# A change to a kernel

A Trainium2 kernel in raw Bass. Each change is traced through the code before it is run; then its result is given, and at the end why.

## The inputs

From the reference program:

~~~python
D_MODEL = 2048
BATCH = 1
SEQ = 512
DEPTH = 1
DEC_BATCH = 8
DEC_SEQ = 8
PAST_LEN = 2048
PAGE_SIZE = 128
A_WINDOWS = (128, 512, 2048)
A_DILATIONS = (1, 4, 16)
A_GROUPS = 3
A_HEADS = 8
A_HEAD_DIM = 128
A_WIDTH = A_HEADS * A_HEAD_DIM
A_QBLOCK = 128
ATT_SCALE = A_HEAD_DIM ** -0.5
SSM_D_INNER = D_MODEL
SSM_HEAD_DIM = 64
SSM_HEADS = SSM_D_INNER // SSM_HEAD_DIM
SSM_GROUPS = 8
SSM_D_STATE = 128
SSM_CONV_W = 4
SSM_CHUNK = 128
SSM_CONV_DIM = SSM_D_INNER + 2 * SSM_GROUPS * SSM_D_STATE
QKV_WIDTH = A_GROUPS * A_WIDTH
IN_SPLITS = (QKV_WIDTH, QKV_WIDTH, QKV_WIDTH, A_WIDTH, SSM_D_INNER, SSM_CONV_DIM, SSM_HEADS, D_MODEL, D_MODEL)
IN_WIDTH = sum(IN_SPLITS)
NORM_EPS = 1e-6
kernel_name = "hybrid_dilated_attn_ssd_step"
_drawn_inputs = setup_inputs
def setup_inputs(seed: int = 0) -> dict:
    key = jax.random.key(seed)
    ks = jax.random.split(key, 24)
    f32 = jnp.float32
    def nrm(k, shape, s):
        return jax.random.normal(k, shape, f32) * s
    wb = [min(w, PAST_LEN) for w in A_WINDOWS]
    kv_shape = lambda n: (DEPTH, DEC_BATCH, n, 2, A_HEADS, A_HEAD_DIM)
    dt0 = jnp.exp(jax.random.uniform(ks[15], (DEPTH, SSM_HEADS), f32, np.log(1e-3), np.log(1e-1)))
    return {
        "x_prompt": nrm(ks[0], (BATCH, SEQ, D_MODEL), 1.0),
        "x_sample": nrm(ks[1], (DEC_BATCH, DEC_SEQ, D_MODEL), 1.0),
        "cache_a_w128": nrm(ks[2], kv_shape(wb[0]), 1.0),
        "cache_a_w512": nrm(ks[3], kv_shape(wb[1]), 1.0),
        "cache_a_w2048": nrm(ks[4], kv_shape(wb[2]), 1.0),
        "state_conv": nrm(ks[5], (DEPTH, DEC_BATCH, SSM_CONV_W - 1, SSM_CONV_DIM), 1.0),
        "state_ssm": nrm(ks[6], (DEPTH, DEC_BATCH, SSM_HEADS, SSM_HEAD_DIM, SSM_D_STATE), 0.1),
        "c_prompt": nrm(ks[7], (BATCH, D_MODEL), 1.0),
        "c_sample": nrm(ks[8], (DEC_BATCH, D_MODEL), 1.0),
        "w_ada": nrm(ks[9], (DEPTH, D_MODEL, 3 * D_MODEL), 0.2 * D_MODEL ** -0.5),
        "b_ada": nrm(ks[10], (DEPTH, 3 * D_MODEL), 0.01),
        "g_pre": 1.0 + nrm(ks[11], (DEPTH, D_MODEL), 0.05),
        "g_post": 1.0 + nrm(ks[12], (DEPTH, D_MODEL), 0.05),
        "w_in": nrm(ks[13], (DEPTH, D_MODEL, IN_WIDTH), D_MODEL ** -0.5),
        "conv_w": nrm(ks[14], (DEPTH, SSM_CONV_W, SSM_CONV_DIM), SSM_CONV_W ** -0.5),
        "conv_b": nrm(ks[16], (DEPTH, SSM_CONV_DIM), 0.01),
        "dt_bias": dt0 + jnp.log(-jnp.expm1(-dt0)),
        "a_log": jnp.log(jax.random.uniform(ks[17], (DEPTH, SSM_HEADS), f32, 1.0, 16.0)),
        "d_skip": 1.0 + nrm(ks[18], (DEPTH, SSM_HEADS), 0.05),
        "g_ssm": 1.0 + nrm(ks[19], (DEPTH, SSM_D_INNER), 0.05),
        "w_o_a": nrm(ks[20], (DEPTH, A_WIDTH, D_MODEL), A_WIDTH ** -0.5),
        "w_o_b": nrm(ks[21], (DEPTH, SSM_D_INNER, D_MODEL), SSM_D_INNER ** -0.5),
        "w_o": nrm(ks[22], (DEPTH, D_MODEL, D_MODEL), D_MODEL ** -0.5),
    }
def setup_inputs(seed=0):
    import zlib
    import numpy as np
    out = dict(_drawn_inputs(seed))
    spreads = {}
    factors = {'g_post': 8.0, 'conv_b': 3.402, 'd_skip': 8.0, 'g_ssm': 8.0, 'w_o_a': 4.46}
    for name, (base, spread) in spreads.items():
        noise = np.random.default_rng([zlib.crc32(name.encode()), seed]).standard_normal(out[name].shape)
        drawn = base * np.exp(spread * noise) if base else spread * noise
        out[name] = __import__('jax').numpy.asarray(drawn.astype(out[name].dtype))
    for name, factor in factors.items():
        out[name] = (out[name] * factor).astype(out[name].dtype)
    return out
~~~

## The kernel

This version passes the check below. Parts that the changes do not touch are left out, as marked.

~~~python
from contextlib import ExitStack
import concourse.bass as bass
from concourse import mybir
F32 = mybir.dt.float32
F32R = mybir.dt.float32r
ACT = mybir.ActivationFunctionType
ALU = mybir.AluOpType
AX = mybir.AxisListType.X
ds = bass.ds
P = 128
D = 2048
KT = D // P
SEQ = 512
NB = 8
NT = 8
SAMP = NB * NT
TOK = SEQ + SAMP
NSEQ = 1 + NB
GROUPS = ((128, 1), (512, 4), (2048, 16))
H = 8
E = 128
AW = H * E
QKV = 3 * AW
COL_K, COL_V, COL_ZA = QKV, 2 * QKV, 3 * QKV
COL_ZB = COL_ZA + AW
COL_XBC = COL_ZB + D
CONV = D + 2 * 8 * 128
COL_DT = COL_XBC + CONV
SH = 32
COL_R = COL_DT + SH
INW = COL_R + 2 * D
CW = 4
SG = 8
HALF = TOK // 2
BC = 256
EPS = 1e-6
SCALE = float(E) ** -0.5
MASK0 = SEQ + 3
SETS = [(2, c, (c,)) for c in range(8)] + [(1, c, (c, c + 4)) for c in range(4)] + [(0, 0, tuple(range(8)))]
NSETS = len(SETS)
def shape_constants():
    import numpy as np
    neg = np.float32(-1e30)
    i = np.arange(P)
    prompt = np.zeros((P, MASK0 + 2 * P), np.float32)
    lag = 4 * i[:, None] + 3 - np.arange(MASK0)[None, :]
    prompt[:, :MASK0] = np.where((lag >= 0) & (lag <= 128), 0, neg)
    dist = i[:, None] - i[None, :]
    prompt[:, MASK0:MASK0 + P] = np.where(dist >= 0, 0, neg)
    prompt[:, MASK0 + P:] = np.where((dist >= 0) & (dist % 4 == 0), 0, neg)
    b, t = np.arange(SAMP) // NT, np.arange(SAMP) % NT
    dec = np.zeros((2, NT, 3, 12), np.float32)
    for g, (_, d) in enumerate(GROUPS):
        for q in range(NT):
            dec[0, q, g, 0:8] = np.where(np.arange(8) >= q // d, 0, neg)
            for half in range(2):
                lag = q - (4 * half + np.arange(4))
                dec[half, q, g, 8:12] = np.where((lag >= 0) & (lag % d == 0), 0, neg)
    dec = np.repeat(dec.reshape(2, 1, -1), P // 2, axis=1).reshape(P, -1)
    causal = (i[:, None] <= i[None, :]).astype(np.float32)
    block = ((b[:, None] == b[None, :]) & (t[:, None] <= t[None, :])).astype(np.float32)
    owner = (b[:, None] == np.arange(NB)[None, :]).astype(np.float32)
    seg = np.ones((SH, TOK), np.float32)
    seg[:, 0:SEQ:P] = 0
    seg[:, SEQ:TOK:NT] = 0
    return {"seg": seg, "ident": np.eye(P, dtype=np.float32), "mask_prompt": prompt, "mask_dec": dec,
            "causal": causal, "block": block, "owner": owner}
class Mem:
    def __init__(self, nc, ctx):
        self.nc, self.ctx = nc, ctx
        self.sems = []
    def sb(self, name, shape, dt=F32):
        return self.ctx.enter_context(self.nc.sbuf_tensor(name, shape, dt))
    def ps(self, name, shape=(P, 512)):
        return self.ctx.enter_context(self.nc.psum_tensor(name, list(shape), F32))
    def sem(self, name):
        if not self.sems:
            self.ctx.callback(self.nc.all_engine_barrier)
            self.ctx.callback(lambda: self.nc.clear_and_free_semaphores(self.sems))
        self.sems.append(self.nc.alloc_semaphore(name=name))
        return self.sems[-1]
    def prime(self, sems):
        engines = (self.nc.sync, self.nc.gpsimd, self.nc.scalar, self.nc.tensor, self.nc.vector)
        for i, sem in enumerate(sems):
            engines[i % len(engines)].sem_inc(sem, 1)
        self.nc.all_engine_barrier()
HEADS0 = 3 * H
BLOCK0 = HEADS0 + 7 * H + 31
UNITS = ([("q", g, h) for g in (2, 1, 0) for h in range(H)]
         + [(kind, g, h) for h in range(H) for kind, g in
            (("k", 0), ("k", 1), ("k", 2), ("v", 0), ("v", 1), ("v", 2), ("z", 0))]
         + [("r", 0, n) for n in range(30)] + [("t", 0, 0)])
for _g in range(SG):
    UNITS += [("x", _g, j) for j in range(4)]
    UNITS += [("s", _g - 1, j) for j in range(2)] if _g else [("r", 0, 30), ("r", 0, 31)]
UNITS += [("s", SG - 1, j) for j in range(2)]
NU1 = len(UNITS)
A0, B0, O0 = NU1, NU1 + KT, NU1 + 2 * KT
UNITS += [(kind, 0, n) for kind in "ABO" for n in range(KT)]
NU = len(UNITS)
KINDS = [kind for kind, _, _ in UNITS]
UNIT = {unit: u for u, unit in enumerate(UNITS)}
NADA = 2 * KT
NGATE = KT
KA = AW // P
STREAM = []
for _u in range(NU):
    STREAM.append(("u", _u))
    if 1 <= _u <= NGATE:
        STREAM.append(("g", _u - 1))
ADA_SLOT = [n if n < NADA - 4 else n + 1 for n in range(NADA)]
SLOT_OF = {entry: NADA + i if i else NADA - 4 for i, entry in enumerate(STREAM)}
ENTRY = {s: entry for entry, s in SLOT_OF.items()}
ENTRY.update({s: ("a", n) for n, s in enumerate(ADA_SLOT)})
SLOT, BEFORE, LOADS = [], [], []
_next = [0, 0]
for _s in range(NADA + len(STREAM)):
    _kind, _n = ENTRY[_s]
    _few = _kind == "u" and BLOCK0 <= _n < A0 + 4
    if _few:
        _slot = _next[1] % 2
        _next[1] += 1
    else:
        _slot = _next[0] % 3
        _next[0] += 1
    _before = [i for i in range(_s) if SLOT[i] == _slot]
    SLOT.append(_slot)
    BEFORE.append(_before[-1] if _before else None)
    LOADS.append(len(_before) + 1)
SLOT_THIRD = min(_s for _s in range(SLOT_OF["u", BLOCK0], len(SLOT)) if SLOT[_s] == 2)
THIRD_LAST = max(_s for _s in range(SLOT_OF["u", BLOCK0]) if SLOT[_s] == 2)
def conv_tile(g, q):
    return (2 * g + q, 2 * g + q, 2 * SG + g, 3 * SG + g)[q]
def unit_cols(u):
    kind, g, n = UNITS[u]
    if kind in "qkv":
        return "qkv".index(kind) * QKV + g * AW + n * E, P
    if kind == "z":
        return COL_ZA + n * E, P
    if kind == "s":
        return COL_ZB + (2 * g + n) * P, P
    if kind == "x":
        return COL_XBC + conv_tile(g, n) * P, P
    if kind == "t":
        return COL_DT, SH
    if kind == "r":
        return COL_R + n * P, P
    return n * P, P
STORED = [kind in "qkzrA" for kind in KINDS]
STORES = [[sum(1 for v in range(u + 1) if v % 2 == c and STORED[v]) for u in range(NU)] for c in range(2)]
EVACS = [sum(1 for v in range(u + 1) if KINDS[v] not in "AB") for u in range(NU)]
HEAD_ROWS = [u for u, kind in enumerate(KINDS) if kind in "kv"]
LAST_ROWS = [u for u, kind in enumerate(KINDS) if kind in "qkv"]
HEAD_DMAS = [{"k": 1, "v": 2}.get(kind, 0) for kind in KINDS]
LAST_DMAS = [{"q": 1, "k": 2, "v": 2}.get(kind, 0) for kind in KINDS]
HEAD_OUT = [16 * sum(HEAD_DMAS[:u + 1]) for u in range(NU)]
LAST_OUT = [16 * sum(LAST_DMAS[:u + 1]) for u in range(NU)]
DCHUNKS = [(s, c) for s in range(NSETS) for c in range(4)]
GRAINS = [(i, t) for i, (s, c) in enumerate(DCHUNKS) for t in SETS[s][2]]
FIRST = [min(n for n, (i, _) in enumerate(GRAINS) if i == j) for j in range(len(DCHUNKS))]
NGR = len(GRAINS)
NCH = len(DCHUNKS)
ATT0 = 61
KEYS0 = 20
def grain_half(n):
    return n * 16 // 17
SOFT0 = KEYS0 + grain_half(NGR) + 1
VALS0 = SOFT0 + 4
NEWS0 = VALS0 + grain_half(NGR) + 1
NEWV0 = NEWS0 + 11
FOLD0 = NEWV0 + 9
SORDER = [(4, SEQ, SAMP)] + [(c, c * P, P) for c in range(4)]
BASE = [2 * (UNIT["x", g, 3] + 1) for g in range(SG)]
LAST_O = 21
SPLIT_OA, SPLIT_Y, SPLIT_M = KT, KT + KA, 2 * KT + KA
def ssm_steps(half):
    found = []
    for g in range(SG):
        o = half - BASE[g]
        if g == SG - 1 and o > 8:
            o = 8 + (o - 8) // 2 if o % 2 == 0 else -1
        if 0 <= o <= LAST_O:
            found.append((g, o))
    return found
def phase_all(nc, A, S):
    with ExitStack() as ctx:
        m = Mem(nc, ctx)
        ident, vec = m.sb("ident_sb", [P, P]), m.sb("vec", [P, 240])
        act = m.sb("act", [P, 2 * KT, TOK], F32R)
        raw = m.sb("w_raw", [P, 3, KT, P])
        wh = m.sb("w_hi", [P, 2, KT, P], F32R)
        wl = m.sb("w_lo", [P, 2, KT, P], F32R)
        ev = m.sb("ev", [P, 2, TOK])
        fold = m.sb("fold", [P, SAMP])
        small = m.sb("small", [P, 40])
        causal, ones = m.sb("causal_sb", [P, P]), m.sb("ones_m", [P, P])
        side = m.sb("side", [P, 18432])
        acc = [m.ps(f"acc{i}", (P, 2, 512)) for i in range(2)]
        ps_t, ps_w, ps_s = m.ps("ps_t"), m.ps("ps_w"), m.ps("ps_s", (P, 1024))
# ... lines 200 to 204 left out
        def y_high(k):
            return act[:, KT + k if k < KA else k - KA, :]
        def y_low(k):
            return act[:, KT + KA + k if k < KA else k, :]
        def y_raw(k):
            return y_low(k).bitcast(F32) if k < KA else yraw[:, k - KA, :]
        def operand(u, k, sl):
            kind = KINDS[u]
            if kind == "A":
                return oH[:, k, sl], oL[:, k, sl]
            if kind == "B":
                return y_high(k)[:, sl], y_low(k)[:, sl]
            return hH[:, k, sl], hL[:, k, sl]
        def depth(u):
            return KA if KINDS[u] == "A" else KT
# ... lines 220 to 292 left out
        def h0(g, j):
            buf = (xa_free if g == SG - 1 else spare)[:, 0:1024] if j else side[:, 6912:7936]
            return buf.rearrange("p (b n) -> p b n", b=NB)
        def hT_buf(g, k):
            return k % 3 if g == SG - 1 else (4 * g + k) % 3
        def hT_loads(g, k):
            return sum(1 for gg in range(g + 1) for kk in range(4) if (gg, kk) <= (g, k) and hT_buf(gg, kk) == hT_buf(g, k))
        def h0T(g, k):
            i = hT_buf(g, k)
            return (xa_free if g == SG - 1 else spare)[:, 512 + 512 * i:1024 + 512 * i] if i else side[:, 7936:8448]
        X, Y, Z = (ps_t, ps_w), ps_s[:, 0:512], ps_s[:, 512:1024]
# ... lines 304 to 311 left out
        def sems(*names):
            return [m.sem(n) for n in names]
# ... lines 314 to 347 left out
        STEPS = 4 * H * 5
        def step_of(half):
            j = half - ATT0
            return (j // 20, j % 20 // 5, j % 5) if 0 <= j < STEPS else None
        def back_of(half):
            j = half - ATT0
            return ((j - 5) // 20, (j - 5) % 20 // 5) if 5 <= j <= STEPS + 4 and j % 5 == 1 else None
        def after(eng, sem, n):
            if n > 0:
                eng.wait_ge(sem, n)
        def out_bank(v, t):
            if v % 2 == 0:
                return ps_s[0:P if t < 4 else SAMP, t * P:(t + 1) * P]
            return ps_t[:, t * P:(t + 1) * P] if t < 4 else ps_w[0:SAMP, 0:P]
        def free_bank(eng, u):
            if KINDS[u] == "A":
                eng.wait_ge(ma_d, u - A0 + 1)
            elif KINDS[u] == "B":
                eng.wait_ge(mr_d, 2 * (u - B0) + 1)
            else:
                eng.wait_ge(evac, EVACS[u])
        @block.sync
        def _(sp):
            def slot_free(s):
# ... lines 372 to 375 left out
                if kind == "u":
                    sp.wait_ge(lo, n + 1)
                    if KINDS[n] == "A":
                        sp.wait_ge(ma_d, n - A0 + 1)
                    if s == SLOT_THIRD:
                        sp.wait_ge(yt, 5 * (SG - 1))
# ... lines 382 to 416 left out
            def gate_weights(n):
                s = SLOT_OF["g", n]
                slot_free(s)
                sp.dma_start(raw[:, SLOT[s], :, :].rearrange("p k n -> p (k n)"), A["w_ada_t"][2 * KT + n]).then_inc(w_in[SLOT[s]], 16)
            def query_rows(gi, a):
                for half in range(2):
                    sp.dma_start(qd[half * 64:half * 64 + 64, a, :, :].rearrange("p t e -> p (t e)"),
                                 S["rows"][0, :, gi].rearrange("p t e -> p (t e)")).then_inc(q_in[a], 16)
            def key_chunk(j):
                if j >= 2:
                    sp.wait_ge(d_mul, FIRST[j - 1])
                s, c = DCHUNKS[j]
                sp.dma_start(kd[:, j % 2, :], A["keys_t"][s, c]).then_inc(d_in[j % 2], 16)
            def new_rows(w, a, sem):
                for half in range(2):
                    sp.dma_start(kd[half * 64:half * 64 + 64, a, 0:1536].rearrange("p (g t e) -> p g t e", g=3, e=E),
                                 S["rows"][w, :, :, 4 * half:4 * half + 4, :]).then_inc(sem, 16)
            def new_queries(gi, a):
                for half in range(2):
                    sp.dma_start(qn[half * 64:half * 64 + 64, a, :, :].rearrange("p t e -> p (t e)"),
                                 S["rows"][0, :, gi].rearrange("p t e -> p (t e)")).then_inc(nq_in, 16)
            def value_chunk(j):
                if j >= 2:
                    sp.wait_ge(d_mul, NGR + FIRST[j - 1])
                s, c = DCHUNKS[j]
                sp.dma_start(kd[:, j % 2, :], A["vals_t"][s, c]).then_inc(d_in[j % 2], 16)
# ... lines 443 to 517 left out
            def dt_loads(half):
                if half == 2 * BLOCK0 + 2:
                    sp.wait_ge(at_g, 4 * H)
                    sp.dma_start(seg, A["seg"]).then_inc(const_in, 16)
# ... lines 522 to 525 left out
                    with nc.allow_non_contiguous_dma(reason="one value a descriptor, once"):
                        for hh in range(2):
                            sp.dma_start(dsk[64 * hh:64 * hh + 64, :], A["d_skip"][0:1, hh:SH:2].to_broadcast((64, KT))).then_inc(const_in, 16)
                if half == 2 * BLOCK0 + 8:
                    sp.wait_ge(dt_d, 5)
                    sp.dma_start(S["csT"], csv).then_inc(cs_out, 16)
            def state_rows(g):
                after(sp, ev_s, 16 * g)
                if g == 0:
                    sp.wait_ge(at_g, 4 * H)
                sp.dma_start(stc.rearrange("p q b k -> p (q b k)"), A["state_conv_t"][g]).then_inc(st_in, 16)
            def log_decays(g, i):
                _, t0, n = SORDER[i]
                after(sp, d4, 7 * g + (0, 0, 3, 4, 5)[i])
                after(sp, el, 4 * g + (0, 0, 1, 1, 2)[i])
                sp.dma_start(csr2[:, i % 2, :, 0:n], S["csT"][4 * g:4 * g + 4, t0:t0 + n].unsqueeze(0).to_broadcast((P, 4, n))).then_inc(csr_in[i % 2], 16)
            def spare_free(g, i):
                if g == 0 and i:
                    sp.wait_ge(lo, ENTRY[THIRD_LAST][1] + 1)
                if g == SG - 1 and i:
                    sp.wait_ge(a_lo, SPLIT_OA + 4)
            def carried(g, k):
                older = [(gg, kk) for gg in range(g + 1) for kk in range(4) if (gg, kk) < (g, k) and hT_buf(gg, kk) == hT_buf(g, k)]
                if older:
                    sp.wait_ge(yt, 5 * older[-1][0] + older[-1][1] + 1)
                spare_free(g, hT_buf(g, k))
                sp.dma_start(h0T(g, k), A["state_t"][g, k]).then_inc(hT_in[hT_buf(g, k)], 16)
            def old_states(g, j):
                after(sp, s_out, 16 * (2 * g + j - 1))
                spare_free(g, j)
                sp.dma_start(h0(g, j), A["state_ssm"][0, :, 4 * g + 2 * j:4 * g + 2 * j + 2].rearrange("b h p n -> (h p) b n")).then_inc(h0_in[j], 16)
            def new_states(g, j):
                sp.wait_ge(sn_a, 4 * g + 2 * j + 2)
                sp.dma_start(A["s_ssm"][0, :, 4 * g + 2 * j:4 * g + 2 * j + 2].rearrange("b h p n -> (h p) b n"), h0(g, j)).then_inc(s_out, 16)
            def ssm_loads(g, o):
                if g == 0 and o == 0:
                    sp.wait_ge(cs_out, 16)
                    sp.wait_ge(os_out, 16)
                if o in (1, 3, 6, 8, 10):
                    log_decays(g, (1, 3, 6, 8, 10).index(o))
                if o == 3:
                    sp.wait_ge(sel_c, g + 1)
                    for dst, rows in ((A["p_conv"][0].rearrange("b k c -> (b k) c"), slice(0, 3)),
                                      (A["s_conv"][0].rearrange("b k c -> (b k) c"), slice(3, 27))):
                        for q, n in ((0, 2), (2, 1), (3, 1)):
                            c0 = conv_tile(g, q) * P
                            sp.dma_start(dst[:, c0:c0 + n * P], selr[rows, q * P:(q + n) * P]).then_inc(conv_out, 16)
                if o in (3, 5, 7, 9):
                    carried(g, o // 2 - 1)
                if o == 4:
                    old_states(g, 0)
                if o == 8:
                    old_states(g, 1)
                if o == 12:
                    new_states(g, 0)
                if o == 18:
                    new_states(g, 1)
                if o == 18:
                    sp.wait_ge(st_c, g + 1)
                    for j in range(2):
                        sp.dma_start(A["p_ssm"][0, 0, 4 * g + 2 * j:4 * g + 2 * j + 2].rearrange("h p n -> (h p) n"), Sout[:, j, :]).then_inc(p_out, 16)
                if o == 21:
                    sp.wait_ge(yn, 2 * g + 2)
                    sp.dma_start(S["ynT"][2 * g * P:(2 * g + 2) * P, :].rearrange("(j p) t -> p j t", p=P), ysq).then_inc(y_out, 16)
            def y_rows(k):
                sp.wait_ge(y_out, 16 * (k // 2 + 1))
                sp.wait_ge(a_in[k % 4], 16 * (k // 4 + 2))
                sp.dma_start(y_raw(k), S["ynT"][k * P:(k + 1) * P, :]).then_inc(a_in[k % 4], 16)
            def out_loads(half):
                if half == 2 * A0 - 4:
                    sp.wait_ge(oa_out, 16 * H)
                    sp.wait_ge(os_out, 16)
                    sp.wait_ge(yd, 10 * (SG - 1))
                    for k in range(4):
                        sp.dma_start(xa2[:, 0, k, :], S["oaT"][k * P:(k + 1) * P, :]).then_inc(a_in[k], 16)
                if half == 2 * A0 - 3:
                    sp.wait_ge(used, A0)
                    for k in range(4, KA):
                        sp.wait_ge(a_in[k % 4], 16)
                        sp.dma_start(oL[:, k, :].bitcast(F32), S["oaT"][k * P:(k + 1) * P, :]).then_inc(a_in[k % 4], 16)
                for k in range(KA):
                    if half == 2 * A0 + 2 + 2 * k:
                        y_rows(k)
                if half == BASE[SG - 1] + 34:
                    sp.wait_ge(s_out, 32 * SG)
                    sp.wait_ge(p_out, 32 * SG)
                    sp.wait_ge(yd, 10 * SG)
                    sp.wait_ge(yr, 2 * SG)
                    for k in range(KA, KT):
                        y_rows(k)
                for n in range(KT):
                    if half == 2 * (B0 + n) - 1:
                        sp.wait_ge(used, B0)
                        sp.wait_ge(stored[(A0 + n) % 2], 16 * STORES[(A0 + n) % 2][A0 + n])
                        sp.wait_ge(yn, 2 * SG)
                        after(sp, mr_d, 2 * (n - 2) + 1)
                        sp.dma_start(mix[:, n, :], S["maT"][n * P:(n + 1) * P, :]).then_inc(mr_in[n % 2], 16)
                        sp.dma_start(rbs[:, n % KA, :], S["projT"][COL_R + D + n * P:COL_R + D + (n + 1) * P, :]).then_inc(mr_in[n % 2], 16)
                if half == 2 * O0 + 1:
                    sp.wait_ge(a_lo, SPLIT_M + KT)
                    sp.wait_ge(gate_out, 16)
                    sp.dma_start(gpost, A["g_post"][0:1, :].to_broadcast((P, D))).then_inc(fin_in, 16)
                    sp.dma_start(gateP, S["gate"][0:1, :].to_broadcast((P, D))).then_inc(fin_in, 16)
                    for b in range(NB):
                        sp.dma_start(gateS[b * NT:(b + 1) * NT, :], S["gate"][b + 1:b + 2, :].to_broadcast((NT, D))).then_inc(fin_in, 16)
            def seen(u):
                lag = 8 if u < BLOCK0 else 6 if u < A0 + 2 else 2 if u < A0 + 4 else 4
                return max(0, 2 * min(u, NGATE + 2) - 4, 2 * u - lag)
            for u in range(NU + 4):
                if 0 < u < NU:
                    weights(u)
                if 1 <= u <= NGATE:
                    gate_weights(u - 1)
                if u == 1:
                    sp.wait_ge(h_t, KT)
                    sp.wait_ge(c_act, 1)
                    sp.dma_start(bgate, A["b_ada"][0:1, 2 * D:3 * D].to_broadcast((NSEQ, D))).then_inc(const_in, 16)
                    sp.dma_start(mprompt, A["mask_prompt"]).then_inc(const_in, 16)
                for half in range(seen(u), seen(u + 1)):
                    if half == 2 * NGATE + 6:
                        sp.wait_ge(gate_d, NGATE)
                        sp.dma_start(S["gate"], grow).then_inc(gate_out, 16)
                    decode_loads(half)
                    attention_loads(half)
                    dt_loads(half)
                    for g in range(SG):
                        if half == 2 * UNIT["x", g, 0]:
                            state_rows(g)
                    for g, o in ssm_steps(half):
                        ssm_loads(g, o)
                    out_loads(half)
            sp.wait_ge(gg_d, 2)
            sp.dma_start(xT[3], A["x_prompt"][0, 3 * P:4 * P, :]).then_inc(c_in, 16)
            sp.dma_start(xT[4][0:SAMP, :], A["x_sample"].rearrange("b t d -> (b t) d")).then_inc(c_in, 16)
            sp.wait_ge(lo, NU)
            for t in range(3):
                sp.dma_start(xT[t], A["x_prompt"][0, t * P:(t + 1) * P, :]).then_inc(x_in, 16)
            for t in (0, 1, 2, 4, 3):
                if t < 4:
                    sp.wait_ge(f_d, t + 1)
                    sp.dma_start(A["y_prompt"][0, t * P:(t + 1) * P, :], outs[t]).then_inc(f_out, 16)
                else:
                    sp.wait_ge(f_p, 1)
                    sp.dma_start(A["y_sample"].rearrange("b t d -> (b t) d"), outs[4][0:SAMP, :]).then_inc(f_out, 16)
            sp.wait_ge(f_out, 5 * 16)
            sp.wait_ge(conv_out, SG * 6 * 16)
            sp.wait_ge(s_out, SG * 32)
            sp.wait_ge(p_out, SG * 32)
        @block.gpsimd
        def _(pool):
            nc.gpsimd.memset(eps, EPS).then_inc(pool_set, 1)
            nc.gpsimd.memset(ones[:, :], 1.0).then_inc(pool_set, 1)
            pieces = [(gi, row, n, b) for b in range(NB) for gi, row, n in
                      [(2, 204 * i, 204) for i in range(10)] + [(1, 168 * i, 168) for i in range(3)] + [(0, 0, 120)]]
            def copy(gi, row, n, b):
                src = cache[gi][b:b + 1, NT + row:NT + row + n, :, :, :].rearrange("b s k h e -> (b s k h e)")
                dst = newbuf[gi][b:b + 1, row:row + n, :, :, :].rearrange("b s k h e -> (b s k h e)")
                pool.dma_start(dst.rearrange("(q x) -> q x", q=16), src.rearrange("(q x) -> q x", q=16)).then_inc(copied, 16)
            def ssm(g, o):
                if o == 4:
                    pool.wait_ge(bt, 5 * g + 1)
                    after(pool, sn_t, 4 * g)
                    if g == 0:
                        pool.wait_ge(const_in, 176)
                    nc.gpsimd.tensor_tensor(Bm, Bt[0:SAMP, 0, :].unsqueeze(1).broadcast_to((SAMP, NB, P)),
                                            owner.unsqueeze(2).broadcast_to((SAMP, NB, P)), ALU.mult).then_inc(bm, 1)
                    pool.wait_ge(bm, g + 1)
                if o in (6, 12):
                    j = o // 12
                    pool.wait_ge(el, 4 * g + 1)
                    pool.wait_ge(h0_in[j], 16 * (g + 1))
                    for hh in range(2):
                        rows = slice(64 * hh, 64 * hh + 64)
                        nc.gpsimd.tensor_tensor(h0(g, j)[rows, :, :], h0(g, j)[rows, :, :],
                                                ElS[rows, 2 * j + hh, NT - 1:SAMP:NT].unsqueeze(2).broadcast_to((64, NB, P)),
                                                ALU.mult).then_inc(sn_m, 1)
                    pool.wait_ge(sn_m, 4 * g + 2 * j + 2)
            def weights_low(u):
                cols = unit_cols(u)[1]
                s, kt = SLOT_OF["u", u], depth(u)
                pool.wait_ge(hi, u + 1)
                if u >= 2:
                    pool.wait_ge(used, u - 1)
                nc.gpsimd.tensor_tensor(wl[:, u % 2, 0:kt, 0:cols], raw[:, SLOT[s], 0:kt, 0:cols],
                                        wh[:, u % 2, 0:kt, 0:cols].bitcast(F32), ALU.subtract).then_inc(lo, 1)
            sent = 0
            weights_low(0)
            for u in range(NU):
                if u + 1 < NU:
                    weights_low(u + 1)
                if 1 <= u < 11 or 85 <= u < A0 or B0 <= u:
                    if sent < len(pieces):
                        copy(*pieces[sent])
# ... lines 719 to 730 left out
        def _(act_e):
# ... lines 732 to 747 left out
            def split_h(k):
                act_e.wait_ge(h_f, k + 1)
                nc.scalar.activation(hH[:, k, :], hF[:, k % 2, :], ACT.Copy).then_inc(a_hi, 1)
            def high(u):
                s, cols, kt = SLOT_OF["u", u], unit_cols(u)[1], depth(u)
                act_e.wait_ge(w_in[SLOT[s]], 16 * (LOADS[s]))
                if u >= 2:
                    act_e.wait_ge(used, u - 1)
                nc.scalar.activation(wh[:, u % 2, 0:kt, 0:cols], raw[:, SLOT[s], 0:kt, 0:cols], ACT.Copy).then_inc(hi, 1)
# ... lines 757 to 769 left out
            def store_samples(u):
                kind, gi, h = UNITS[u]
                n, w = LAST_ROWS.index(u), "qkv".index(kind)
                act_e.wait_ge(smp_t, n + 1)
                if n:
                    act_e.wait_ge(smp_out, LAST_OUT[u - 1])
                nc.scalar.activation(tokst[0:SAMP, 4, :], ps_t[0:SAMP, 0:E], ACT.Copy).then_inc(smp_c, 1)
                act_e.wait_ge(smp_c, n + 1)
                act_e.dma_start(S["rows"][w].rearrange("(b h) g t e -> h g b t e", h=H)[h, gi], tokst[0:SAMP, 4, :]).then_inc(smp_out, 16)
                if kind != "q":
                    win = GROUPS[gi][0]
                    act_e.dma_start(newbuf[gi][:, win - NT:win, w - 1, h, :], tokst[0:SAMP, 4, :]).then_inc(smp_out, 16)
            def ev_free(u):
                v = u - 2
                while v >= 0 and KINDS[v] in "stB":
                    v -= 2
                if v < 0:
# ... lines 787 to 818 left out
            def store_a(n):
                u = A0 + n
                act_e.wait_ge(ma_d, n + 1)
                act_e.dma_start(S["maT"][n * P:(n + 1) * P, :], ev[:, u % 2, :]).then_inc(stored[u % 2], 16)
            def attention(half):
# ... lines 824 to 834 left out
                j = half - ATT0 - 3
                if j >= 20 and j % 20 == 0 and j <= 20 * H:
                    h = j // 20 - 1
                    act_e.wait_ge(at_g, 4 * h + 4)
# ... lines 839 to 854 left out
            def dt_part(half):
                if half == 2 * BLOCK0 + 5:
                    act_e.wait_ge(dt_d, 2)
                    nc.scalar.activation(dn, dn, ACT.Exp).then_inc(dt_a, 1)
                    act_e.wait_ge(dt_a, 1)
                    act_e.wait_ge(pool_set, 2)
                    nc.scalar.activation(dn, dn, ACT.Ln, bias=ones[0:SH, 0:1]).then_inc(dt_a, 1)
                    nc.scalar.activation(hv[:, 2:3], hv[:, 1:2], ACT.Exp).then_inc(dt_a, 1)
# ... lines 863 to 912 left out
            def split_oa():
                act_e.wait_ge(used, A0)
                for k in range(KA):
                    act_e.wait_ge(a_in[k % 4], 16 * (k // 4 + 1))
                    src = xa2[:, 0, k, :] if k < 4 else oL[:, k, :].bitcast(F32)
                    nc.scalar.activation(oH[:, k, :], src, ACT.Copy).then_inc(a_hi, 1)
            def split_y(k):
                act_e.wait_ge(a_in[k % 4], 16 * (k // 4 + 3))
                if k >= KA:
                    act_e.wait_ge(used, B0)
                nc.scalar.activation(y_high(k), y_raw(k), ACT.Copy).then_inc(a_hi, 1)
            def split_m(n):
                act_e.wait_ge(used, O0)
                act_e.wait_ge(mr_d, 2 * n + 2)
                nc.scalar.activation(hH[:, n, :], mix[:, n, :], ACT.Copy).then_inc(a_hi, 1)
            def squares(v):
                act_e.wait_ge(o_c, 2 * v + 2)
                if v == 0:
                    act_e.wait_ge(f_sum, 1)
                for t in range(5):
                    n = P if t < 4 else SAMP
                    if 5 * v + t:
                        act_e.wait_ge(sq_done, 5 + 5 * v + t)
                    nc.scalar.activation(junk[0:n, :], out_bank(v, t), ACT.Square, accum_out=fsum[0:n, t, v:v + 1]).then_inc(sq_done, 1)
# ... lines 937 to 941 left out
            for u in range(NU):
                if u == A0:
                    split_oa()
                if u and u - 1 in HEAD_ROWS:
                    store_rows(u - 1)
                if KINDS[u - 1] == "A":
                    store_a(u - 1 - A0)
                if u == O0:
                    for n in range(KT):
# ... lines 951 to 956 left out
                for k in range(KA):
                    if u == A0 + 2 + k:
                        split_y(k)
                if u == B0:
# ... lines 961 to 964 left out
                if u + 2 < NU:
                    high(u + 2)
                if u and u - 1 in LAST_ROWS:
                    store_samples(u - 1)
                attention(2 * u + 1)
# ... lines 970 to 985 left out
        def _(pe):
# ... lines 987 to 992 left out
            def vectors():
                pe.wait_ge(v_in, 80)
                nc.tensor.transpose(ps_w[:, 0:112], vrows, ident[0:112, 0:112])
                nc.tensor.transpose(ps_w[:, 128:256], cwrows, ident[:, :]).then_inc(v_t, 1)
            def partial_sums(src, n):
                for k in range(KT):
                    q = 32 * (k % 4)
                    mm = nc.tensor.matmul(ps_s[q:q + 32, (n % 2) * 512:(n % 2) * 512 + P], c32[:, k, :], raw[:, SLOT[src], k, :],
                                          start=(k < 4), stop=(k >= KT - 4))
                mm.then_inc(ada_used, 1)
            def modulation(n):
                s = ADA_SLOT[n]
                pe.wait_ge(w_in[SLOT[s]], 16 * LOADS[s])
                if n >= 2:
                    pe.wait_ge(part_c, n - 1)
                partial_sums(s, n)
            def feature_sums(n):
                pe.wait_ge(part_c, n + 1)
                if n == 0:
                    pe.wait_ge(set_up, 8)
                if n >= 2:
                    pe.wait_ge(mod_done, n - 1)
                nc.tensor.matmul((ps_t, ps_w)[n % 2][:, 0:NSEQ], part[:, n % 2, :], pick, start=True, stop=True).then_inc(part_t, 1)
            def columns(k):
                if k >= 2:
                    pe.wait_ge(h_f, k - 1)
                for t in range(5):
                    n = P if t < 4 else SAMP
                    mm = nc.tensor.transpose(ps_h[k % 2][:, t * P:t * P + n], x[0:n, t, k * P:(k + 1) * P], ident[0:n, 0:n])
                mm.then_inc(h_t, 1)
# ... lines 1023 to 1035 left out
            def gate(n):
                s = SLOT_OF["g", n]
                pe.wait_ge(w_in[SLOT[s]], 16 * (LOADS[s]))
                if n >= 2:
                    pe.wait_ge(part_c, NADA + n - 1)
                partial_sums(s, n)
            def gate_rows(n):
                pe.wait_ge(part_c, NADA + n + 1)
                if n:
                    pe.wait_ge(gate_d, n)
                nc.tensor.matmul(ps_w[0:NSEQ, 0:P], pick, part[:, n % 2, :], start=True, stop=True).then_inc(part_t, 1)
            def multiply(u, half):
                c, cols, kt, kind = u % 2, unit_cols(u)[1], depth(u), KINDS[u]
                first = {0: 0, A0: SPLIT_OA, B0: SPLIT_Y, O0: SPLIT_M}.get(u)
                if first is not None and half == 1:
                    return
                if half == 0:
# ... lines 1053 to 1068 left out
            def token_rows(u):
                n = HEAD_ROWS.index(u)
                pe.wait_ge(evac, EVACS[u])
                pe.wait_ge(smp_c, sum(1 for v in LAST_ROWS if v < u))
                for t in range(4):
                    mm = nc.tensor.transpose(ps_t[:, t * P:(t + 1) * P], ev[:, u % 2, t * P:(t + 1) * P], ident[:, :])
                mm.then_inc(tok_t, 1)
            def sample_rows(u):
                pe.wait_ge(evac, EVACS[u])
                if u:
                    pe.wait_ge(smp_c, sum(1 for v in LAST_ROWS if v < u))
                if u in HEAD_ROWS:
                    pe.wait_ge(tok_c, HEAD_ROWS.index(u) + 1)
                nc.tensor.transpose(ps_t[0:SAMP, 0:P], ev[:, u % 2, SEQ:TOK], ident[:, :]).then_inc(smp_t, 1)
# ... lines 1083 to 1114 left out
            def fold_halves():
                pe.wait_ge(o_add, 5)
                for t in range(NT):
                    mm = nc.tensor.matmul(ps_t[:, t * SAMP:(t + 1) * SAMP], og[:, 0, t, :], fold[:, :], start=True, stop=True)
                mm.then_inc(fold_t, 1)
            def dt_columns():
                pe.wait_ge(dt_d, 5)
                pe.wait_ge(at_pc, 4 * H)
                for c, t0, n in SORDER:
                    mm = nc.tensor.transpose(Y[0:n, c * SH:(c + 1) * SH], dtv[:, t0:t0 + n], ident[0:SH, 0:SH])
                for c, t0, n in SORDER:
                    mm = nc.tensor.transpose(Z[0:n, c * SH:(c + 1) * SH], csv[:, t0:t0 + n], ident[0:SH, 0:SH])
                mm.then_inc(dt_t, 1)
            def columns_of(g, i):
                xa = xa2[:, g % 2]
                _, t0, n = SORDER[i]
                if i == 0:
                    after(pe, cb_m, 5 * g)
                elif i == 1:
                    pe.wait_ge(sel_c, g + 1)
                else:
                    pe.wait_ge(bt, 5 * g + i - 1)
                for q in range(3):
                    mm = nc.tensor.transpose(X[i % 2][0:n, q * P:(q + 1) * P], xa[:, q, t0:t0 + n], ident[:, :])
                mm.then_inc(tt, 1)
            def products(g, i):
                xa = xa2[:, g % 2]
                _, t0, n = SORDER[i]
                if i < 2:
                    pe.wait_ge(bt, 5 * g + 4 + i)
                else:
                    pe.wait_ge(cb_m, 5 * g + i - 1)
                nc.tensor.matmul(X[(i + 1) % 2][0:n, 0:n], xa[:, 2, t0:t0 + n], xa[:, 3, t0:t0 + n], start=True,
                                 stop=True).then_inc(cb_t, 1)
# ... lines 1149 to 1183 left out
            def states_new(g, k):
                pe.wait_ge(xe, 5 * g + 1)
                pe.wait_ge(bm, g + 1)
                if k == 0:
                    after(pe, rt, 2 * g)
                    if g == 0:
                        pe.wait_ge(dt_c, 4)
                else:
                    pe.wait_ge(sd, 7 * g + (0, 1, 5, 7)[k])
                j, half = k // 2, k % 2
                nc.tensor.matmul(Z, xds[:, 2 * j:2 * j + 2, :].rearrange("p h q -> p (h q)"),
                                 Bm[:, 4 * half:4 * half + 4, :].rearrange("p b n -> p (b n)"), start=True, stop=True).then_inc(sn_t, 1)
# ... lines 1196 to 1230 left out
            def back(v):
                u = O0 + v
                pe.wait_ge(evac, EVACS[u])
                if v >= 2:
                    pe.wait_ge(o_c, 2 * (v - 1))
                    pe.wait_ge(sq_done, 5 + 5 * (v - 1))
                for t in range(5):
                    n = P if t < 4 else SAMP
                    mm = nc.tensor.transpose(out_bank(v, t), ev[:, u % 2, t * P:t * P + n], ident[:, :])
                mm.then_inc(o_t, 1)
            for u in range(NU):
                multiply(u, 0)
                if u and u - 1 in HEAD_ROWS:
                    token_rows(u - 1)
                attention(2 * u)
                if 2 <= u <= NGATE + 1:
                    gate_rows(u - 2)
                for g, o in ssm_steps(2 * u):
                    ssm(g, o)
                multiply(u, 1)
                if u and u - 1 in LAST_ROWS:
                    sample_rows(u - 1)
                attention(2 * u + 1)
                for g, o in ssm_steps(2 * u + 1):
                    ssm(g, o)
                if 1 <= u <= NGATE:
                    gate(u - 1)
                if u == FOLD0 // 2:
                    pe.wait_ge(smp_c, len(LAST_ROWS))
                    fold_halves()
                if u == BLOCK0 + 4:
                    dt_columns()
                if u > O0:
# ... lines 1264 to 1266 left out
        def _(dve):
            TT, TS, TR = nc.vector.tensor_tensor, nc.vector.tensor_scalar, nc.vector.tensor_reduce
            STT, TC = nc.vector.scalar_tensor_tensor, nc.vector.tensor_copy
# ... lines 1270 to 1284 left out
            def partials(n):
                dve.wait_ge(ada_used, n + 1)
                if n >= 2:
                    dve.wait_ge(part_t, n - 1)
                nc.vector.tensor_copy(part[:, n % 2, :], ps_s[:, (n % 2) * 512:(n % 2) * 512 + P]).then_inc(part_c, 1)
            def modulate(n):
                k = n // 2
                dve.wait_ge(part_t, n + 1)
                src = (ps_t, ps_w)[n % 2][:, 0:NSEQ]
                if n % 2 == 0:
                    TS(mod[:, k, 0:NSEQ], src, vec[:, k:k + 1], None, ALU.add).then_inc(mod_done, 1)
                else:
                    TS(mod[:, k, NSEQ:2 * NSEQ], src, b1[:, k:k + 1], vec[:, 48 + k:49 + k], ALU.add, ALU.mult).then_inc(mod_done, 1)
            def low(k):
                dve.wait_ge(a_hi, k + 1)
                TT(hL[:, k, :], hF[:, k % 2, :], hH[:, k, :].bitcast(F32), ALU.subtract).then_inc(a_lo, 1)
            def normed(k):
                dve.wait_ge(mod_done, 2 * k + 2)
                dve.wait_ge(h_t, k + 1)
                hs = hF[:, k % 2, SEQ:TOK].rearrange("p (b t) -> p b t", t=NT)
                bank = acc[k % 2][:, :, :].rearrange("p a n -> p (a n)")
                psm = bank[:, SEQ:TOK].rearrange("p (b t) -> p b t", t=NT)
                TT(hs, psm, mod[:, k, NSEQ + 1:2 * NSEQ].unsqueeze(2).broadcast_to((P, NB, NT)), ALU.mult).then_inc(h_m, 1)
                TS(hF[:, k % 2, 0:SEQ], bank[:, 0:SEQ], mod[:, k, NSEQ:NSEQ + 1], mod[:, k, 0:1], ALU.mult, ALU.add)
                dve.wait_ge(h_m, k + 1)
                TT(hs, hs, mod[:, k, 1:NSEQ].unsqueeze(2).broadcast_to((P, NB, NT)), ALU.add).then_inc(h_f, 1)
                low(k)
# ... lines 1312 to 1328 left out
            def gate_partials(n):
                dve.wait_ge(ada_used, NADA + n + 1)
                if n >= 2:
                    dve.wait_ge(part_t, NADA + n - 1)
                nc.vector.tensor_copy(part[:, n % 2, :], ps_s[:, (n % 2) * 512:(n % 2) * 512 + P]).then_inc(part_c, 1)
            def gate(n):
                dve.wait_ge(part_t, NADA + n + 1)
                if n == 0:
                    dve.wait_ge(const_in, 48)
                TT(grow[:, n * P:(n + 1) * P], ps_w[0:NSEQ, 0:P], bgate[:, n * P:(n + 1) * P], ALU.add).then_inc(gate_d, 1)
            def key_grain(n):
# ... lines 1340 to 1344 left out
                if n == 0:
                    dve.wait_ge(q_in[0], 32)
                if j == 32 and first:
                    dve.wait_ge(q_in[1], 32)
                if j == 48 and first:
                    dve.wait_ge(q_in[0], 64)
                if n:
# ... lines 1352 to 1356 left out
            def key_news(gi, a, x0):
                for x in range(2):
                    n, t = x0 + x, slice(4 * x, 4 * x + 4)
                    if n:
                        dve.wait_ge(n_sum, n)
                    TT(prod.rearrange("p (t r e) -> p t r e", t=4, r=4),
                       kd[:, 0, gi * 512:gi * 512 + 512].rearrange("p (r e) -> p r e", e=E).unsqueeze(1).broadcast_to((P, 4, 4, E)),
                       qn[:, a, t, :].unsqueeze(2).broadcast_to((P, 4, 4, E)), ALU.mult).then_inc(n_mul, 1)
                    dve.wait_ge(n_mul, n + 1)
                    TR(sn[:, t, gi, :], prod.rearrange("p (t r e) -> p t r e", t=4, r=4), AX, ALU.add).then_inc(n_sum, 1)
# ... lines 1367 to 1382 left out
            def merge(n):
                TT(og[:, 0, :, :], og[:, 0, :, :], og[:, 1, :, :], ALU.add).then_inc(o_add, 1)
                dve.wait_ge(o_add, n)
# ... lines 1386 to 1486 left out
            def gated():
                dve.wait_ge(fold_t, 1)
                dve.wait_ge(zd_in, 16)
                TT(oS.rearrange("p (h b t) -> p h b t", h=H, b=NB),
                   ps_t[:, :].rearrange("p (t b h) -> p h b t", t=NT, b=NB),
                   zd.rearrange("p (h b t) -> p h b t", h=H, b=NB), ALU.mult).then_inc(os_g, 1)
            def dt_part(half):
                u = UNIT["t", 0, 0]
                if half == 2 * BLOCK0 + 5:
                    dve.wait_ge(const_in, 176)
                    dve.wait_ge(evac, EVACS[u])
                    TS(dr, dt_raw, hv[:, 0:1], None, ALU.add).then_inc(dt_d, 1)
                    dve.wait_ge(dt_d, 1)
                    STT(dn, dr, -1.0, dr, ALU.mult, ALU.min).then_inc(dt_d, 1)
                if half == 2 * BLOCK0 + 7:
                    dve.wait_ge(dt_a, 3)
                    STT(dtv, dr, 0.0, dn, ALU.max, ALU.add).then_inc(dt_d, 1)
# ... lines 1504 to 1506 left out
                    nc.vector.tensor_tensor_scan(csv, seg, dn, 0.0, ALU.mult, ALU.add).then_inc(dt_d, 1)
                if half == 2 * BLOCK0 + 10:
                    dve.wait_ge(dt_t, 1)
                    for dst, bank in ((dtt, Y), (cst, Z)):
                        TC(dst[:, 0:4, :], bank[:, 0:4 * SH].rearrange("p (c h) -> p c h", c=4)).then_inc(dt_c, 1)
                        TC(dst[0:SAMP, 4, :], bank[0:SAMP, 4 * SH:5 * SH]).then_inc(dt_c, 1)
            def conv(g, q):
# ... lines 1514 to 1533 left out
                TS(xs, es[:, :, 3:11], w[3], bias, ALU.mult, ALU.add).then_inc(cv, 1)
                for lag in (1, 2, 3):
                    dve.wait_ge(cv, 8 * n + 2 * lag)
                    STT(xp[:, lag:], ev[:, c, 0:SEQ - lag], w[3 - lag], xp[:, lag:], ALU.mult, ALU.add).then_inc(cv, 1)
                    STT(xs, es[:, :, 3 - lag:11 - lag], w[3 - lag], xs, ALU.mult, ALU.add).then_inc(cv, 1)
            def decays(g, i):
                c, t0, n = SORDER[i]
# ... lines 1541 to 1597 left out
            def states_add(g, k):
                dve.wait_ge(sn_m, 4 * g + 2 * (k // 2) + 2)
                dve.wait_ge(sn_t, 4 * g + k + 1)
                hv4 = h0(g, k // 2)[:, 4 * (k % 2):4 * (k % 2) + 4, :].rearrange("p b n -> p (b n)")
                TT(hv4, hv4, Z, ALU.add).then_inc(sn_a, 1)
            def ssm(g, o):
                if g == 0 and o == 2:
                    dve.wait_ge(const_in, 176)
                    dve.wait_ge(os_g, 1)
# ... lines 1607 to 1641 left out
            def gate_a(n):
                u = A0 + n
                s, c = SLOT_OF["u", u], u % 2
                ra = raw[:, SLOT[s], :, :].rearrange("p k n -> p (k n)")[:, KA * P:KA * P + TOK]
                dve.wait_ge(used, u + 1)
                dve.wait_ge(ra_in[SLOT[s]], 16 * sum(1 for v in range(A0, u + 1) if SLOT[SLOT_OF["u", v]] == SLOT[s]))
                if n >= 2:
                    dve.wait_ge(stored[c], 16 * STORES[c][u - 2])
                TT(ev[:, c, :].rearrange("p (a n) -> p a n", a=2), acc[c][:, :, 0:HALF],
                   ra.rearrange("p (a n) -> p a n", a=2), ALU.mult).then_inc(ma_d, 1)
            def gate_b(n):
# ... lines 1653 to 1656 left out
                if n < 2:
                    dve.wait_ge(stored[c], 16 * STORES[c][A0 + KT - 2 + n])
                else:
                    dve.wait_ge(mr_d, 2 * n - 2)
# ... lines 1661 to 1664 left out
            def low_m(n):
                dve.wait_ge(a_hi, SPLIT_M + n + 1)
                TT(hL[:, n, :], mix[:, n, :], hH[:, n, :].bitcast(F32), ALU.subtract).then_inc(a_lo, 1)
            def low_oa(k):
                dve.wait_ge(a_hi, SPLIT_OA + k + 1)
                src = xa2[:, 0, k, :] if k < 4 else oL[:, k, :].bitcast(F32)
                TT(oL[:, k, :], src, oH[:, k, :].bitcast(F32), ALU.subtract).then_inc(a_lo, 1)
            def low_y(k):
                dve.wait_ge(a_hi, SPLIT_Y + k + 1)
                TT(y_low(k), y_raw(k), y_high(k).bitcast(F32), ALU.subtract).then_inc(a_lo, 1)
            outP = side[:, 0:4 * D].rearrange("p (t d) -> p t d", t=4)
            def copy_out(v):
                dve.wait_ge(o_t, v + 1)
                cols = slice(v * P, (v + 1) * P)
                src, smp = (ps_t[:, :], ps_w[0:SAMP, 0:P]) if v % 2 else (ps_s[:, 0:512], ps_s[0:SAMP, 512:640])
                if v == 0:
                    dve.wait_ge(gg_d, 2)
                TT(outP[:, :, cols], src.rearrange("p (t c) -> p t c", t=4), gateP[:, cols].unsqueeze(1).broadcast_to((P, 4, P)),
                   ALU.mult).then_inc(o_c, 1)
                TT(outs[4][0:SAMP, cols], smp, gateS[0:SAMP, cols], ALU.mult).then_inc(o_c, 1)
# ... lines 1685 to 1687 left out
            for half in range(2 * NU):
                u = half // 2
                if half % 2 == 0 and u:
                    if KINDS[u - 1] == "A":
                        gate_a(u - 1 - A0)
                    if KINDS[u - 1] == "B":
                        gate_b(u - 1 - B0)
                if u == A0 and half % 2 == 0:
                    for k in range(KA):
                        low_oa(k)
                if half % 2 and 1 <= u <= NGATE:
                    gate_partials(u - 1)
                if half % 2 == 0 and 2 <= u <= NGATE + 1:
                    gate(u - 2)
                for n in grains.get(half - KEYS0, ()):
# ... lines 1703 to 1712 left out
                for g, o in ssm_steps(half):
                    if half % 2 == 0:
                        ssm(g, o)
                if half % 2 and KINDS[u - 1] == "x":
                    conv(*UNITS[u - 1][1:])
                for g, o in ssm_steps(half):
                    if half % 2:
                        ssm(g, o)
                if half % 2:
                    for k in range(KA):
                        if u == A0 + 2 + k:
                            low_y(k)
                if half == 2 * B0:
# ... lines 1726 to 1730 left out
                if half == 2 * O0 + 2:
                    dve.wait_ge(a_lo, SPLIT_M + KT)
                    nc.vector.memset(fsum, 0.0).then_inc(f_sum, 1)
                if half % 2 == 0 and u - 2 >= O0:
                    copy_out(u - 2 - O0)
                if half == 2 * O0 + 3:
# ... lines 1737 to 1753 left out
NORM_ORDER = [[], [], [], [], [], [0, 1], [2, 3], [4, 5], [6, 7], [8], [9], [10], [11], [12], [13], [14]]
NAMES = ("x_prompt", "x_sample", "cache_a_w128", "cache_a_w512", "cache_a_w2048", "state_ssm",
         "c_prompt", "c_sample", "b_ada", "g_pre", "g_post", "conv_w", "conv_b", "dt_bias", "a_log",
         "d_skip", "g_ssm")
OUTS = (("y_prompt", (1, SEQ, D)), ("y_sample", (NB, NT, D)),
# ... lines 1759 to 1762 left out
def build(nc, A):
    S = {"gate": nc.dram_tensor("gate", (NSEQ, D), F32).ap(),
         "projT": nc.dram_tensor("projT", (INW, TOK), F32).ap(),
         "csT": nc.dram_tensor("csT", (SH, TOK), F32).ap(),
         "ynT": nc.dram_tensor("ynT", (D, TOK), F32).ap(),
         "maT": nc.dram_tensor("maT", (D, TOK), F32).ap(),
         "oaT": nc.dram_tensor("oaT", (AW, TOK), F32).ap(),
         "kvtok": nc.dram_tensor("kvtok", (SEQ, QKV), F32).ap(),
         "rows": nc.dram_tensor("rows", (3, NB * H, 3, NT, E), F32).ap()}
    phase_all(nc, A, S)
def layouts(inputs):
    import numpy as np
    def tiles(w):
        k, n = w.shape
        return np.ascontiguousarray(w.reshape(k // P, P, n // P, P).transpose(2, 1, 0, 3)).reshape(n // P, P, (k // P) * P)
# ... lines 1778 to 1798 left out
def kernel(**inputs):
# ... lines 1800 to 1810 left out
    for name, a in arrays.items():
        A[name[3:]] = nc.dram_tensor(name, a.shape, mybir.dt.from_np(a.dtype), kind="ExternalInput").ap()
    for name, shape in OUTS:
        A[name] = nc.dram_tensor(f"out_{name}", shape, F32, kind="ExternalOutput").ap()
# ... lines 1815 to 1818 left out
~~~

## The check

Each version is built for the chip and then run in the instruction-level simulator with its race detector on. The run must end, and the outputs must be finite and agree with the reference within bounds. A version can fail by a data race, a semaphore race, a deadlock, NaN or inf, wrong values, a read of memory that it has not written, or a refusal by the build. The simulator fills memory that was never written with NaN and refuses most reads of bytes that still belong to an earlier tile.

## Change 1, to the kernel above

~~~diff
--- before.py
+++ after.py
@@ -116,7 +116,7 @@
 _next = [0, 0]
 for _s in range(NADA + len(STREAM)):
     _kind, _n = ENTRY[_s]
-    _few = _kind == "u" and BLOCK0 <= _n < A0 + 4
+    _few = _kind == "u" and NGATE + 2 <= _n < A0 + 4
     if _few:
         _slot = _next[1] % 2
         _next[1] += 1
@@ -629,7 +629,7 @@
                     for b in range(NB):
                         sp.dma_start(gateS[b * NT:(b + 1) * NT, :], S["gate"][b + 1:b + 2, :].to_broadcast((NT, D))).then_inc(fin_in, 16)
             def seen(u):
-                lag = 8 if u < BLOCK0 else 6 if u < A0 + 2 else 2 if u < A0 + 4 else 4
+                lag = 8 if u < NGATE + 2 else 6 if u < A0 + 2 else 2 if u < A0 + 4 else 4
                 return max(0, 2 * min(u, NGATE + 2) - 4, 2 * u - lag)
             for u in range(NU + 4):
                 if 0 < u < NU:
~~~

### Trace

1. The diff, hunk by hunk.
- `_few` now starts at unit `NGATE + 2` = 18 instead of `BLOCK0`. It alters `SLOT`, `BEFORE`, `LOADS` and `THIRD_LAST`, hence the slots of `raw`, `w_in`, `ra_in` and every wait formed from them.
- `seen(u)` uses lag 6 from u = 18 instead of 111. It alters at which trip sync issues the loads of each half. No shape or new operand appears.

2. Numbers. `UNITS` has 24 q, 56 k/v/z, 30 r and one t, so `BLOCK0` = 111. Then come 32 x, 16 s and 2 r, so `A0` = 161. In the stream, unit 0 is s = 28, unit 16 is s = 63, gate 15 is s = 64, unit 17 is s = 65, and unit n ≥ 17 is s = 48 + n.

3. First trips. Up to s = 65 the slot is s % 3. Unit 18 (s = 66) takes slot 0 after s = 63, and unit 19 takes slot 1 after s = 64, gate 15. Both match the old assignment. Unit 20 moves from slot 2 to slot 0, after unit 18.

4. Does `spare_free` wait for the wrong thing? `THIRD_LAST` becomes 65, whose entry is `("u", 17)`, so `sp.wait_ge(lo, ENTRY[THIRD_LAST][1] + 1)` waits for 18. Slot 2 stays unused from then until `SLOT_THIRD`; its last reader is covered.

5. Can a middle trip block? At u = 60, `weights` follows unit 58: lo ≥ 59. The pool needs `used` ≥ 57, i.e. unit 56 multiplied. `seen(60)` = 114, so halves up to 113 = 2*56+1 are already issued. Lag 6 covers that. At the join, `seen(18)` = 32, `seen(19)` = 32, `seen(20)` = 34: no half is skipped. The bodies of `attention_loads` and `decode_loads` are partly left out; nothing printed disagrees.

6. Do the counts follow? `high` waits on `16 * (LOADS[s])` and `gate_a` sums over `SLOT`, both computed from the new table. They agree with the new slots.

7. The end of the two-slot range. Old: units A0..A0+3 had (u-111) % 2 = 0, 1, 0, 1. New: (u-18) % 2 = 1, 0, 1, 0. The three-slot counter stands at 66 rather than 159, both 0 mod 3, so A0+4 takes slot 0, A0+5 slot 1, A0+6 slot 2 in both versions. The predecessor of A0+4 in slot 0 was A0+2; it is now A0+3.

8. What does that wait need? `slot_free` is partly left out, but prints `sp.wait_ge(ma_d, n - A0 + 1)` for a kind A entry. For A0+4 it was 3 and is now 4. The fourth `ma_d` comes from `gate_a(3)`, which the vector queue reaches at half 2*A0+8.

9. What precedes it on that queue? At odd half 2*A0+7, u = A0+3, `if u == A0 + 2 + k: low_y(k)` runs `low_y(1)`, waiting `a_hi` ≥ `SPLIT_Y + 2`. That is `split_y(1)` on the scalar engine, waiting `a_in[1]` ≥ 48. The increments are 16 from the `xa2` load k = 1, 16 from the `oL` load k = 5, and 16 from `y_rows(1)`.

10. When is `y_rows(1)` issued? At half 2*A0+4. `seen(A0+3)` = 2*A0+6-2 = 2*A0+4, and `seen(A0+4)` = 2*A0+8-4 = 2*A0+4, so trip A0+3 issues no half. Half 2*A0+4 falls in trip A0+4, after `weights(A0+4)`.
The circle: `weights(A0+4)` needs `ma_d` 4; `gate_a(3)` stands behind `low_y(1)`; that needs `split_y(1)`, which needs `y_rows(1)`, behind `weights(A0+4)` on sync.

11. Was the old order open? Then `ma_d` 3 was enough, from `gate_a(2)` at half 2*A0+6. Before it stands `low_y(0)`, fed by `y_rows(0)` at half 2*A0+2, issued in trip A0+2. No circle there. The Trainium skill's overview, "The Big Picture", says each engine has its own instruction stream and synchronizes only through semaphores; no other queue issues `y_rows(1)`.

12. Weighing. Third-slot reuse and the load counts hold, and no earlier printed access loses its order. The flipped parity makes a circular wait on every schedule at unit A0+4, so the forecast is a deadlock among sync, scalar and vector.

Verdict before the run: it deadlocks (chance of passing: 3 in 100).

### Result

The version deadlocked.

~~~text
DeadlockException: Deadlock detected!
simulate(): machine quiescent with 6 timeline(s) still parked — deadlock:
  Core 0: ACT waits for SP, SP waits for DVE, DVE waits for ACT.
  Core 0: ACT is stuck at I-5078 (EventSemaphore, just before kernel.py:756): w_in0 (Sem104) is 1536 and must be >= 1552. SP I-1210 (DMACopy, kernel.py:392) would add 16, but SP is stuck at it; 14 more instructions would add to it.
  Core 0: SP is stuck at I-1210 (DMACopy, kernel.py:392): ma_d (Sem232) is 3 and must be >= 4. DVE I-32898 (TensorTensor, kernel.py:1650) would add 1, but comes 2 instructions after I-32894, where DVE is stuck; 12 more instructions would add to it.
  Core 0: DVE is stuck at I-32894 (TensorTensor, kernel.py:1674): a_hi (Sem130) is 25 and must be >= 26. ACT I-5083 (Activation, kernel.py:923) would add 1, but comes 3 instructions after I-5078, where ACT is stuck; 30 more instructions would add to it.
  Core 0: PL is stuck at I-2226 (EventSemaphore, just before kernel.py:709): hi_done (Sem134) is 165 and must be >= 166. ACT I-5079 (Activation, kernel.py:756) would add 1, but comes 1 instruction after I-5078, where ACT is stuck; 43 more instructions would add to it.
  Core 0: PE is stuck at I-25065 (EventSemaphore, just before kernel.py:1064): lo_done (Sem135) is 165 and must be >= 166. PL I-2227 (TensorTensor, kernel.py:709) would add 1, but comes 1 instruction after I-2226, where PL is stuck; 43 more instructions would add to it.
~~~

## Trying a fix

Steps 7 to 10 found it: SP parked at `ma_d` 3 of 4, DVE at `a_hi` 25 of 26, ACT at `w_in0` 1536 of 1552. The shifted start flipped the parity. Seeding the two-slot counter with 1 restores slot 0 for A0 and A0+2, leaving `seen` alone.

~~~diff
--- before.py
+++ after.py
@@ -114,5 +114,5 @@
 ENTRY.update({s: ("a", n) for n, s in enumerate(ADA_SLOT)})
 SLOT, BEFORE, LOADS = [], [], []
-_next = [0, 0]
+_next = [0, 1]
 for _s in range(NADA + len(STREAM)):
     _kind, _n = ENTRY[_s]
~~~

Every slot from unit 111 on equals the passing version, so `weights(A0+4)` needs only `ma_d` 3. The new risk is unit 18: it now waits for gate 15 in slot 1. Halves through 31 are issued by then, as in the old wait of unit 19, but ACT stands at `high(18)`. That holds if unit 15 is evacuated earlier, which is likely. Units 20 to 110 keep their distance of two. Chance of passing: 88 in 100.

The patched version passed the check.

The pass confirms that unit 18 can wait for gate 15 and that seeding the counter opens the circle; the patched version was not run on a chip. It cures the fault and keeps both changed lines. Unit 18 now follows gate 15 instead of unit 16, and unit 19 follows unit 16 instead of gate 15. The forecast's early evacuation of unit 15 was a guess at left-out lines. The seed 1 fits only while `A0 - NGATE` is odd.

## Why change 1 failed

A wait stated as a count is safe only if the work that brings the count does not itself stand behind the waiting instruction, along any chain of queues. Before the change, the load of unit `A0 + 4` replaced `A0 + 2` in slot 0, whose product comes before `low_y(1)` on the vector queue, and that order protected these lines.

The rule comes from the code's waits and queue order. The Trainium skill's page "Debugging Trainium Hangs" lists unsatisfiable waits as a cause, so a chip would hang too (not run).

The trace in hindsight. The forecast was right. Steps 7 to 10 decided it, and they hold. The message shows ACT parked one stage earlier than step 10 has it, at `high(A0 + 4)`, with `split_y(1)` still ahead; the trace left out that nearer edge, though either closes a circle. Step 5 leaned on partly unseen loads; the failing run got to unit `A0 + 4` without parking, and the patched version, with the same distance between loads there, ran to the end. Step 8 read the partly printed `slot_free`, and the message bears it out.

To carry over. When a change moves the start of a rotating slot range, recompute which entry each load at the far end replaces, and check that the work which ends the wait for that entry is not behind anything that needs the load, or that needs what the waiting queue issues after it, on any engine's queue.
